# A change to a kernel

A Trainium2 kernel in Tile for eight cores. Each change is traced through the code before it is run; then its result is given, and at the end why.

## The inputs

From the reference program:

~~~python
D_MODEL = 1024
BATCH = 1
SEQ = 512
DEPTH = 2
N_MIXERS = 2
N_A_LAYERS = (DEPTH + 1) // 2
N_B_LAYERS = DEPTH // 2
DIL_CONFIGS = ((128, 1), (512, 4), (2048, 16))
N_GROUPS = len(DIL_CONFIGS)
A_HEADS = 8
A_HEAD_DIM = 128
A_WIDTH = A_HEADS * A_HEAD_DIM
A_QKV_COLS = 3 * N_GROUPS * A_WIDTH
B_HEADS = 8
Q_LORA = 256
KV_LORA = 128
NOPE_DIM = 128
ROPE_DIM = 64
V_DIM = 128
QK_DIM = NOPE_DIM + ROPE_DIM
B_IN_COLS = Q_LORA + KV_LORA + ROPE_DIM
D_FF = 4 * D_MODEL
ROPE_THETA = 10000.0
EPS = 1e-6
Q_BLOCK = 128
NEG_FILL = -1e30
kernel_name = "hybrid_dilated_mla_encoder"
_drawn_inputs = setup_float32
def setup_float32(seed: int = 0) -> dict:
    key = jax.random.key(0)
    ks = jax.random.split(key, 16)
    def w(k, shape, fan_in):
        return jax.random.normal(k, shape, jnp.float32) * (fan_in ** -0.5)
    def gain(k, shape):
        return 1.0 + 0.05 * jax.random.normal(k, shape, jnp.float32)
    return {
        "x": jax.random.normal(ks[0], (BATCH, SEQ, D_MODEL), jnp.float32),
        "norm_mix": gain(ks[1], (DEPTH, D_MODEL)),
        "norm_ffn": gain(ks[2], (DEPTH, D_MODEL)),
        "a_w_qkv": w(ks[3], (N_A_LAYERS, D_MODEL, A_QKV_COLS), D_MODEL),
        "a_q_gain": gain(ks[4], (N_A_LAYERS, N_GROUPS, A_HEAD_DIM)),
        "a_k_gain": gain(ks[5], (N_A_LAYERS, N_GROUPS, A_HEAD_DIM)),
        "a_w_o": w(ks[6], (N_A_LAYERS, A_WIDTH, D_MODEL), A_WIDTH),
        "b_w_in": w(ks[7], (N_B_LAYERS, D_MODEL, B_IN_COLS), D_MODEL),
        "b_q_a_gain": gain(ks[8], (N_B_LAYERS, Q_LORA)),
        "b_w_qb": w(ks[9], (N_B_LAYERS, Q_LORA, B_HEADS * QK_DIM), Q_LORA),
        "b_kv_a_gain": gain(ks[10], (N_B_LAYERS, KV_LORA)),
        "b_w_kvb": w(ks[11], (N_B_LAYERS, KV_LORA, B_HEADS * (NOPE_DIM + V_DIM)), KV_LORA),
        "b_q_gain": gain(ks[12], (N_B_LAYERS, QK_DIM)),
        "b_k_gain": gain(ks[13], (N_B_LAYERS, QK_DIM)),
        "b_w_o": w(ks[14], (N_B_LAYERS, B_HEADS * V_DIM, D_MODEL), B_HEADS * V_DIM),
        "ffn_w1": w(jax.random.fold_in(ks[15], 0), (DEPTH, D_MODEL, D_FF), D_MODEL),
        "ffn_w2": w(jax.random.fold_in(ks[15], 1), (DEPTH, D_FF, D_MODEL), D_FF),
    }
def setup_float32(seed=0):
    import zlib
    import numpy as np
    out = dict(_drawn_inputs(seed))
    spreads = {}
    factors = {'norm_mix': 3.711,
     'a_q_gain': 8.0,
     'a_k_gain': 8.0,
     'b_q_a_gain': 8.0,
     'b_kv_a_gain': 4.39,
     'b_q_gain': 8.0,
     'b_k_gain': 8.0}
    for name, (base, spread) in spreads.items():
        noise = np.random.default_rng([zlib.crc32(name.encode()), seed]).standard_normal(out[name].shape)
        drawn = base * np.exp(spread * noise) if base else spread * noise
        out[name] = __import__('jax').numpy.asarray(drawn.astype(out[name].dtype))
    for name, factor in factors.items():
        out[name] = (out[name] * factor).astype(out[name].dtype)
    return out
def setup_inputs():
    return {k: jnp.asarray(v).astype(jnp.bfloat16) for k, v in setup_float32(0).items()}
~~~

## The kernel

This version passes the check below. Parts that the changes do not touch are left out, as marked.

~~~python
import math
import ml_dtypes
import numpy as np
from concourse import bass, mybir
BF = mybir.dt.bfloat16
F16 = mybir.dt.float16
F32 = mybir.dt.float32
F32R = mybir.dt.float32r
ET = mybir.EngineType
ACTF = mybir.ActivationFunctionType
ALU = mybir.AluOpType
AX = mybir.AxisListType
S, D, P, NC = 512, 1024, 128, 8
EPS = 1e-6
NEG = -1e30
ALL8 = ("core_a", "core_b", "hbm")
G8 = [list(range(NC))]
# ... lines 18 to 24 left out
def _rope_tables(d):
# ... lines 26 to 29 left out
    s = np.concatenate([np.sin(ang), np.sin(ang)], -1).T
    return np.ascontiguousarray(c), np.ascontiguousarray(s)
def _consts():
    bf, f16 = ml_dtypes.bfloat16, np.float16
    p = np.arange(P)
    d = p[None] - p[:, None]
    m1 = np.where(np.abs(d) <= 64, 0.0, NEG)
    m2 = np.where(d % 4 == 0, 0.0, NEG)
    m0 = [np.where(np.abs(4 * d + e) <= 64, 0.0, NEG) for e in range(-3, 4)]
    c0 = np.eye(P).astype(bf)
    c1 = np.concatenate([m1, m2] + m0, 1).astype(bf)
    c128, s128 = _rope_tables(128)
    s128[0:64] *= -1.0
    c64, s64 = _rope_tables(64)
# ... lines 44 to 50 stand in the diff
    out = outs[0]
    c0, c1, cs, c2 = _consts()
    d_c0 = nc.inline_tensor(c0, name="c_0")
    d_c1 = nc.inline_tensor(c1, name="c_1")
    d_cs = nc.inline_tensor(cs, name="c_s")
    d_c2 = nc.inline_tensor(c2, name="c_2")
    mm = nc.tensor.matmul
    act = nc.scalar.activation
    V = nc.vector
    G = nc.gpsimd
    pid = nc.sync.partition_id()
    with tc.sbuf_pool(name="wp", bufs=1) as wp, tc.sbuf_pool(name="sb", bufs=2) as sb, tc.psum_pool(
        name="pp", bufs=8
    ) as pp, tc.manual_schedule(engines={ET.PE, ET.Activation, ET.DVE, ET.SP, ET.Pool}):
        dma = nc.sync.dma_start
        def ps(shape, dt=F32, name="ps"):
            return pp.tile(shape, dt, name=name, tag="ps")
# ... lines 68 to 73 left out
        eye_b = eye16[:]
# ... lines 75 to 79 left out
        NG = 45
# ... lines 81 to 96 left out
        t_cs = wp.tile([P, 1024], F32, name="t_cs")
# ... lines 98 to 111 left out
        dma(out=t_c1[:], in_=d_c1[:, :])
        for g in range(3):
            load_qkv(6 + g, 2, g)
        xo = wp.tile([64, D], BF, name="xo")
        dma(out=xo[:], in_=x2d[bass.ds(pid * 64, 64), :])
        def load_w(name, ap2d, kt, cols, tag=None, t=None, step=2):
            t = wp.tile([P, kt, cols], BF, name=name, tag=tag or name) if t is None else t
            src = ap2d.rearrange("(k p) c -> p k c", p=P)
            for k in range(0, kt, step):
                dma(out=t[:, k : k + step, :], in_=src[:, k : k + step, :])
            return t
        wo_a = load_w("wo_a", ins["a_w_o"][0], 8, D)
        w1 = [None, None]
        w2 = [None, None]
        w1[0] = load_w("w1_0", ins["ffn_w1"][0], 8, 512, step=4)
        w2[0] = load_w("w2_0", ins["ffn_w2"][0], 4, D)
        w_in = wp.tile([P, 8, 512], BF, name="w_in")
        dma(out=w_in[:, :, 0:448], in_=ins["b_w_in"][0].rearrange("(k p) c -> p k c", p=P))
        w_qb = wp.tile([P, 2, 256], BF, name="w_qb")
        dma(out=w_qb[:, :, 0:192], in_=ins["b_w_qb"][0].rearrange("(k p) c -> p k c", p=P))
# ... lines 132 to 140 stand in the diff
        zer = wp.tile([P, S], BF, name="zer")
        V.memset(zer[:], 0.0)
        def warm(n, cols=512):
            w_ = ps([P, S], name="warm")
            for _ in range(n):
# ... lines 146 to 152 stand in the diff
        warm(12)
        eye_r = wp.tile([P, P], F32R, name="eye_r")
        V.tensor_copy(eye_r[:], eye_b)
        eye_t = wp.tile([P, P], F16, name="eye_t")
        V.tensor_copy(eye_t[:], eye_b)
        eye_h = eye_t[:]
        def rsqrt(dst, src, scale, eps=True, name="lnv", bufs=2):
            n = src.shape[0]
            lnv = sb.tile(list(src.shape), F32, name=name, bufs=bufs)
            act(lnv[:], src, ACTF.Ln, bias=epsc[0:n, :] if eps else 0.0, scale=scale)
            act(dst, lnv[:], ACTF.Exp, scale=-0.5)
# ... lines 164 to 173 left out
        gt = wp.tile([P, NG], F32, name="gt")
# ... lines 175 to 210 left out
        def rope_in(n):
# ... lines 212 to 214 left out
            sq = sb.tile([P, S], F32R, name="sq", bufs=3)
            act(sq[:], pr[:], ACTF.Square)
            sw = sb.tile([P, S], F32, name="sw")
# ... lines 218 to 233 left out
        def head_ssq(n):
            c, g = units[n]
            sq = st[n]["sq"]
# ... lines 237 to 247 left out
        def head_rstd(n):
            c, g = units[n]
            pq = st[n]["pq"]
            if c == 1:
                rk = sb.tile([P, S], F32, name="rk")
# ... lines 253 to 310 left out
        def v_gemm(r):
# ... lines 312 to 320 left out
            dst = Vh[:, r].rearrange("p g d -> p (g d)")
# ... lines 322 to 326 left out
        def scores12(h):
            sp = ps([P, 2, 2, P], name="s12")
# ... lines 329 to 335 left out
        def scores0(r):
            sp = ps([P, 4, P], name="s0")
# ... lines 338 to 352 left out
        def weights(den):
            ds = sb.tile([P, 1], F32, name="ds")
            V.tensor_reduce(ds[:], den[:], AX.X, ALU.add)
            dg = sb.tile([P, P], F16, name="dg")
            rd = sb.tile([P, 1], F32, name="rd")
            V.reciprocal(rd[:], ds[:])
            V.tensor_scalar_mul(dg[:], eye_h, rd[:])
            return dg
        def transp(pb, dg):
            pta = ps([P, 4, P], name="pta")
            ptb = ps([P, 2, P], name="ptb")
            for c in range(6):
                mm(pta[:, c] if c < 4 else ptb[:, c - 4], pb[:, c], dg[:], start=True, stop=True)
            pts = sb.tile([P, 6, P], F16, name="pts", bufs=3)
# ... lines 367 to 373 stand in the diff
            if r % 2 == 0:
                po[h] = ps([P, 2, P], name="po")
            o = po[h][:, r % 2]
            for c in range(4):
                mm(o, Vh[:, c, 0, :], pts[:, c], start=(c == 0), stop=False)
# ... lines 379 to 389 stand in the diff
        head_ssq(5)
        head_rstd(5)
        V.tensor_scalar_mul(nrq3[:], rq3[:], -1.0)
        a0 = scores0(0)
        v_gemm(0)
        e0 = softmax(0, *a0)
        a1 = scores0(1)
        e1 = softmax(1, *a1)
        a2 = scores0(2)
        e2 = softmax(2, *a2)
        d0 = weights(e0[1])
        v_gemm(1)
        d1 = weights(e1[1])
        a3 = scores0(3)
        p0 = transp(e0[0], d0)
        v_gemm(2)
        e3 = softmax(3, *a3)
        d2 = weights(e2[1])
        p1 = transp(e1[0], d1)
        v_gemm(3)
        p2 = transp(e2[0], d2)
# ... lines 411 to 453 stand in the diff
                    b[f"yr{i}"] = t[:].rearrange("p (r f) -> p r f", r=NC)
                else:
                    b["yr3"] = t[:, 0:512].rearrange("p (r f) -> p r f", r=NC)
                    b["yr4"] = t[:, 512:1024].rearrange("p (r f) -> p r f", r=NC)
                b[f"t{i}"] = t
            if li:
                b["o"] = wp.tile([64, 8192], BF, name="xall", tag="wo_a")
# ... lines 461 to 717 stand in the diff
            V.tensor_reduce(m_[:], sps[i][:], AX.X, ALU.max)
            V.tensor_mul(nbs[:, i : i + 1], m_[:], nrqs[:, i : i + 1])
        def b_exp(i):
            pb = sb.tile([P, S], F16, name="pb", tag="pb0", bufs=4)
            dn = sb.tile([P, 1], F32, name="dn")
            act(pb[:], sps[i][:], ACTF.Exp, bias=nbs[:, i : i + 1], scale=rqs[:, i : i + 1], accum_out=dn[:])
            return pb, dn
        def b_diag(dn):
            rd = sb.tile([P, 1], F32, name="rd")
            V.reciprocal(rd[:], dn[:])
            dg = sb.tile([P, P], F16, name="dg")
            V.tensor_scalar_mul(dg[:], eye_h, rd[:])
            return dg
        def b_transp(pb, dg):
            pts = sb.tile([P, 4, P], F16, name="ptsb", tag="pts", bufs=3)
            halves = [ps([P, 2, P], name="pt") for _ in range(2)]
            for k in range(4):
                mm(halves[k // 2][:, k % 2], pb[:, k * P : (k + 1) * P], dg[:], start=True, stop=True)
# ... lines 736 to 784 stand in the diff
~~~

## The check

Each version is built for the chip and then run in the instruction-level simulator with its race detector on. The run must end, and the outputs must be finite and agree with the reference within bounds. A version can fail by a data race, a semaphore race, a deadlock, NaN or inf, wrong values, a read of memory that it has not written, or a refusal by the build. The simulator fills memory that was never written with NaN and refuses most reads of bytes that still belong to an earlier tile. Tile gives a tile its slot at its first write; tiles of one tag take their slots in the order in which the code first writes them, while other ready work may be reordered; a deadlock over slots is found when the kernel is built. The race detector takes semaphore waits and drains, with what follows from them, as order. Queue order serves between TensorE's matmuls and transposes, except in the row-tile case below; on another engine it does not order a compute instruction's write after an earlier compute instruction's read, whatever the distance. It also counts as data races, when nothing orders them, two engines on one PSUM bank and 32-partition quadrant, reads included; two matmuls from different row tiles of one tiling mode into one bank and quadrant; and two Pool instructions in which different Q7 cores both read or both write the same 16 partitions, the cores being counted from each operand's start partition. A wait on an engine's compute instruction covers its earlier compute instructions. Most reads of SBUF or PSUM bytes last written under another tensor's name are refused, padding included.

## Change 1, to the kernel above

~~~diff
--- before.py
+++ after.py
@@ -44,7 +44,11 @@
     cs = np.concatenate([c128, s128], 1).astype(np.float32)
     s64[0:32] *= -1.0
     e64 = np.concatenate([np.eye(64), np.eye(64)], 0)
-    c2 = np.concatenate([np.concatenate([c64, s64], 0), e64], 1).astype(f16)
+    n = np.arange(S).reshape(8, 16, 2, 2)
+    allt = n.transpose(2, 0, 3, 1).reshape(-1)
+    own = n.transpose(0, 2, 3, 1).reshape(-1)
+    cs_ = np.concatenate([c64, s64], 0)
+    c2 = np.concatenate([cs_[:, allt], cs_[:, own], e64], 1).astype(f16)
     return c0, c1, cs, c2
 def kernel(tc, ins, outs):
     nc = tc.nc
@@ -132,9 +136,9 @@
         w_kvb = load_w("w_kvb", ins["b_w_kvb"][0], 1, 256, step=1)
         t_c2 = wp.tile([P, 512 + 64], F16, name="t_c2")
         dma(out=t_c2[:, 0:512], in_=d_c2[:, 0:512])
-        dma(out=t_c2[:, 512:576], in_=d_c2[:, bass.ds(pid * 64, 64)])
+        dma(out=t_c2[:, 512:576], in_=d_c2[:, bass.ds(pid * 64 + 512, 64)])
         t_c3 = wp.tile([P, 64], F16, name="t_c3")
-        dma(out=t_c3[:], in_=d_c2[:, 512:576])
+        dma(out=t_c3[:], in_=d_c2[:, 1024:1088])
         cs64, cs_own, fold = t_c2[:, 0:512], t_c2[:, 512:576], t_c3[:]
         ones_b = wp.tile([P, P], BF, name="ones_b")
         V.memset(ones_b[:], 1.0)
@@ -146,7 +150,7 @@
                 mm(w_[:, 0:cols], ones_b[:], zer[:, 0:cols], start=True, stop=True)
         epsc = wp.tile([P, 1], F32, name="epsc")
         V.memset(epsc[:], EPS)
-        latm = wp.tile([P, 4, 64], F16, name="latm")
+        latm = wp.tile([P, 2, 4, 32], F16, name="latm")
         V.memset(latm[:], 0.0)
         ones_r = wp.tile([P, P], F32R, name="ones_r")
         V.tensor_copy(ones_r[:], ones_b[:])
@@ -367,7 +371,7 @@
             V.tensor_copy(pts[:, 0:4], pta[:])
             nc.scalar.copy(pts[:, 4:6], ptb[:])
             return pts
-        oT = wp.tile([P, S], F16, name="oT")
+        oT = [wp.tile([P, NC, 32], F16, name=f"oT{h}") for h in range(2)]
         po = [None, None]
         def pv_mm(r, pts):
             h = r // 2
@@ -379,11 +383,12 @@
             mm(o, Vh[:, r, 1, :], pts[:, 4], start=False, stop=False)
             mm(o, Vh[:, r, 2, :], pts[:, 5], start=False, stop=True)
             if r % 2 == 1:
-                dst = oT[:].rearrange("d (m r) -> d r m", r=4)[:, 2 * h : 2 * h + 2, :]
+                dst = oT[h][:].rearrange("d s (r m) -> d r s m", r=2)
+                src = po[h][:].rearrange("d r (s m) -> d r s m", s=NC)
                 if h:
-                    V.tensor_copy(dst, po[h][:])
+                    V.tensor_copy(dst, src)
                 else:
-                    nc.scalar.copy(dst, po[h][:])
+                    nc.scalar.copy(dst, src)
         nrq3 = wp.tile([P, 4, 3], F32, name="nrq3")
         scores12(0)
         scores12(1)
@@ -411,43 +416,21 @@
         d3 = weights(e3[1])
         pv_mm(0, p0)
         pv_mm(1, p1)
-        p3 = transp(e3[0], d3)
-        pv_mm(2, p2)
-        xoT = wp.tile([P, 8, 64], F32, name="xoT", tag="xoT")
-        tpo = ps([P, 8, 64], BF, name="tpo")
-        for k in range(8):
-            nc.tensor.transpose(tpo[:, k, :], xo[:, k * P : (k + 1) * P], eye_b[0:64, 0:64])
-        pv_mm(3, p3)
-        nc.scalar.copy(xoT[:], tpo[:])
         late = wp.tile([P, 16384], BF, name="late", tag="tW")
         lv = lambda o, k, c: late[:, o : o + k * c].rearrange("p (k c) -> p k c", k=k)
-        for w_, o in ((w_in, 384), (w_qb, 128)):
-            V.tensor_copy(w_[:, :, o + 64 : o + 96], w_[:, :, o + 32 : o + 64])
-            V.tensor_copy(w_[:, :, o + 96 : o + 128], w_[:, :, o : o + 32])
-        wq16 = wp.tile([P, 2, 256], F16, name="wq16")
-        for k in range(2):
-            V.tensor_scalar_mul(wq16[:, k, :], w_qb[:, k, :], gt[:, 38 + k : 39 + k])
-        wk16 = wp.tile([P, 256], F16, name="wk16")
-        V.tensor_scalar_mul(wk16[:], w_kvb[:, 0, :], gt[:, 40:41])
-        o256 = wp.tile([P, 2, P], BF, name="o256")
-        V.memset(o256[:, 0, :], 1.0 / 256)
-        V.memset(o256[:, 1, :], 1.0 / 128)
-        gr = wp.tile([P, 2], F32, name="gr")
-        V.tensor_copy(gr[0:64, :], gt[0:64, 43:45])
-        V.tensor_copy(gr[64:96, :], gt[32:64, 43:45])
-        V.tensor_copy(gr[96:128, :], gt[0:32, 43:45])
-        gqk = wp.tile([P, 1], F32, name="gqk")
-        V.tensor_mul(gqk[:], gt[:, 41:42], gt[:, 42:43])
         A2A, AG = "R p S f -> S p R f", "R p f -> S p R f"
         def send(cc, i, dst, src, kind):
             pat = {"rearrange": kind} if kind is A2A else {"repeat": kind}
             inc = cc.remote_dma_broadcast_einops(dst, src, remote_sem=cc.sems[i], **pat)
             cc.wait_inc(cc.sems[i], inc, acquire=[dst])
+        PIECES = ((0, (0, 1, 2, 3)), (0, (4, 5, 6, 7)), (1, (0, 1, 2, 3)), (1, (4, 5)), (1, (6, 7)))
+        hs = lambda h: slice(32 * h, 32 * h + 32)
         def buffers(li):
             dt = BF if li else F16
-            b = {"og": wp.tile([P, NC, 64], F16, name=f"og{li}", tag="og")}
-            for i in range(2):
-                b[f"xg{i}"] = wp.tile([P, 2, NC, P], dt, name=f"xg{li}_{i}", tag=f"B{i}")
+            b = {}
+            for h in range(2):
+                b[f"og{h}"] = wp.tile([P, NC, 32], F16, name=f"og{li}_{h}", tag=f"og{h}")
+                b[f"xg{h}"] = wp.tile([P, 2, NC, P], dt, name=f"xg{li}_{h}", tag=f"B{h}")
             for i in range(4):
                 t = wp.tile([P, 1024], dt, name=f"yr{li}_{i}", tag=("qT1", "kT1", "qT2", "kT2")[i])
                 if i < 3:
@@ -461,257 +444,318 @@
             else:
                 b["rb"] = wp.tile([P, NC, 64], F32, name="rb", tag="kT0")
             return b
-        def out_proj(cc, b, oT_, wo, resid, li):
-            og = b["og"]
-            send(cc, 0, og[:], oT_[:].rearrange("p (s f) -> p s f", s=NC), A2A)
-            warm(4)
-            x1 = wp.tile([P, 8, 64], F32, name=f"x1_{li}", tag="qT0")
-            sq = sb.tile([P, 8, 64], F32R, name="sqx", tag="u")
-            gx = wp.tile([P, 8, 64], BF if li else F16, name=f"gx{li}", tag="gx")
-            rg = sb.tile([P, 8, 64], F32, name="rg", tag="w")
-            g0 = 22 + 8 * li
-            V.tensor_mul(rg[:], resid[:], gt[:, g0 : g0 + 8].unsqueeze(2).to_broadcast([P, 8, 64]))
-            pys = [ps([P, 2, 64], name="py") for _ in range(4)]
-            for q in range(4):
-                sl = slice(2 * q, 2 * q + 2)
-                for f in range(2):
-                    ft = 2 * q + f
-                    for h in range(NC):
-                        mm(
-                            pys[q][:, f, :],
-                            wo[:, h, ft * P : (ft + 1) * P],
-                            og[:, h, :],
-                            start=(h == 0),
-                            stop=(h == NC - 1),
-                        )
-                for f in range(2):
-                    ft = 2 * q + f
-                    V.scalar_tensor_tensor(
-                        gx[:, ft], pys[q][:, f], gt[:, g0 + ft : g0 + ft + 1], rg[:, ft], ALU.mult, ALU.add
-                    )
-                send(cc, 1 + q, b[f"xg{q // 2}"][:, q % 2], gx[:, sl].rearrange("p k t -> p (k t)"), AG)
-                V.tensor_add(x1[:, sl], pys[q][:], resid[:, sl])
-                act(sq[:, sl], x1[:, sl], ACTF.Square)
-            r2 = wp.tile([P, 64], F32, name=f"r2_{li}")
-            def stats():
+        def bc(ap, n):
+            return ap.unsqueeze(2).to_broadcast([P, ap.shape[1], n])
+        class Mix:
+            def __init__(self, cc, b, oTs, wo, resid, li):
+                self.__dict__.update(cc=cc, b=b, oTs=oTs, wo=wo, resid=resid, li=li)
+                self.x1 = wp.tile([P, 8, 64], F32, name=f"x1_{li}", tag="qT0")
+                self.sq = sb.tile([P, 8, 64], BF, name="sqx", tag="u")
+                self.gx = wp.tile([P, 2, 8, 32], BF if li else F16, name=f"gx{li}", tag="gx")
+                self.r2 = wp.tile([P, 64], F32, name=f"r2_{li}")
+            def send_heads(self, h):
+                send(self.cc, h, self.b[f"og{h}"][:], self.oTs[h][:], A2A)
+            def proj(self, h):
+                b, li, x1 = self.b, self.li, self.x1
+                og, g0 = b[f"og{h}"], 22 + 8 * li
+                for q in range(2):
+                    sl = slice(4 * q, 4 * q + 4)
+                    py = ps([P, 4, 32], name="py")
+                    for f in range(4):
+                        ft = 4 * q + f
+                        for k in range(NC):
+                            mm(
+                                py[:, f, :],
+                                self.wo[:, k, ft * P : (ft + 1) * P],
+                                og[:, k, :],
+                                start=(k == 0),
+                                stop=(k == NC - 1),
+                            )
+                    V.tensor_add(x1[:, sl, hs(h)], py[:], self.resid[:, sl, hs(h)])
+                    gx = self.gx[:, h, sl]
+                    V.tensor_mul(gx, x1[:, sl, hs(h)], bc(gt[:, g0 + 4 * q : g0 + 4 * q + 4], 32))
+                    send(self.cc, 2 + 2 * h + q, b[f"xg{h}"][:, q], gx.rearrange("p k t -> p (k t)"), AG)
+                    act(self.sq[:, sl, hs(h)], x1[:, sl, hs(h)], ACTF.Square)
+            def stats(self):
+                r2, b = self.r2, self.b
                 pss = ps([P, 64], name="pss")
                 for k in range(8):
-                    mm(pss[:], ones_r[:], sq[:, k, :], start=(k == 0), stop=(k == 7))
-                if li:
+                    mm(pss[:], ones_b[:], self.sq[:, k, :], start=(k == 0), stop=(k == 7))
+                if self.li:
                     ms = sb.tile([P, 64], F32, name="ms")
                     V.tensor_scalar(ms[:], pss[:], 1.0 / D, EPS, ALU.mult, ALU.add)
                     V.reciprocal(r2[:], ms[:])
                 else:
                     rsqrt(r2[:], pss[:], 1.0 / D, name="ln64")
-                    send(cc, 5, b["rb"][:], r2[:], AG)
+                    send(self.cc, 6, b["rb"][:], r2[:], AG)
                     dma(out=gate[:, 0:8], in_=b["rb"][0:1, 0, 0:8])
-                    w1[1], w2[1] = ffn_loads()
-            return x1, r2, stats
-        def ffn(cc, b, li, sem0, on_reduced, x1, r2, stats):
-            dt = BF if li else F16
-            aT = wp.tile([P, 4, S], dt, name=f"aT{li}", tag="t_cs")
-            pas = [ps([P, NC, 64], name="pa") for _ in range(4)]
-            for step in ((0,), (1,), (2, 3)):
+                    w1[1] = load_w("", ins["ffn_w1"][1], 8, 512, t=lv(8192, 8, 512), step=4)
+                    w2[1] = load_w("", ins["ffn_w2"][1], 4, D, t=lv(12288, 4, D))
+        class Ffn:
+            def __init__(self, mix):
+                self.mix, self.li, self.cc, self.b = mix, mix.li, mix.cc, mix.b
+                li = self.li
+                self.dt = BF if li else F16
+                self.aT = wp.tile([P, 4, 2, 256], self.dt, name=f"aT{li}", tag="t_cs")
+                self.x2 = wp.tile([P, 8, 64], BF if li else F32, name=f"x2_{li}")
+                self.ypa = wp.tile([P, 4096], self.dt, name=f"yp{li}", tag="C8")
+                self.pa = {}
+            def up_mm(self, h, m, q):
+                if q == 0:
+                    self.pa[h, m] = ps([P, NC, 32], name="pa")
+                for k in range(4):
+                    mm(
+                        self.pa[h, m][:],
+                        w1[self.li][:, 4 * q + k, m * P : (m + 1) * P],
+                        self.b[f"xg{h}"][:, q, :, k * 32 : (k + 1) * 32],
+                        start=(q == 0 and k == 0),
+                        stop=(q == 1 and k == 3),
+                    )
+            def relu2(self, h, m):
+                li, pa = self.li, self.pa[h, m]
+                zr = sb.tile([P, NC, 32], self.dt if li else F32, name="zr", tag="sw")
+                at = self.aT[:, m, h].rearrange("p (r t) -> p r t", r=NC)
+                if li:
+                    act(zr[:], pa[:], ACTF.Relu)
+                    V.tensor_mul(at, zr[:], zr[:])
+                else:
+                    V.scalar_tensor_tensor(zr[:], pa[:], 0.0, self.b["rb"][:, :, hs(h)], ALU.max, ALU.mult)
+                    act(at, zr[:], ACTF.Square)
+            def up(self, after_first):
                 for m in range(4):
-                    for q in step:
-                        for k in range(2):
-                            mm(
-                                pas[m][:],
-                                w1[li][:, 2 * q + k, m * P : (m + 1) * P],
-                                b[f"xg{q // 2}"][:, q % 2, :, k * 64 : (k + 1) * 64],
-                                start=(q == 0 and k == 0),
-                                stop=(q == 3 and k == 1),
-                            )
-                    if step[0] < 2:
-                        if step[0] == 0 and m == 3:
-                            stats()
-                        continue
-                    zr = sb.tile([P, NC, 64], dt if li else F32, name="zr", tag="sw")
-                    at = aT[:, m, :].rearrange("p (r t) -> p r t", r=NC)
-                    for h in ((slice(0, 8),) if m < 3 else (slice(0, 4), slice(4, 8))):
-                        if li:
-                            act(zr[:, h], pas[m][:, h], ACTF.Relu)
-                            V.tensor_mul(at[:, h], zr[:, h], zr[:, h])
-                        else:
-                            V.scalar_tensor_tensor(zr[:, h], pas[m][:, h], 0.0, b["rb"][:, h], ALU.max, ALU.mult)
-                            act(at[:, h], zr[:, h], ACTF.Square)
-            x2 = wp.tile([P, 8, 64], BF if li else F32, name=f"x2_{li}")
-            ypa = wp.tile([P, 4096], dt, name=f"yp{li}", tag="C8")
-            def w2_ft(ft):
-                pc = [ft in p_ for p_ in PIECES].index(True)
-                n = len(PIECES[pc])
-                t = ft - PIECES[pc][0]
-                yp = ypa[:, 512 * PIECES[pc][0] : 512 * (PIECES[pc][0] + n)].rearrange(
-                    "p (s t f) -> p s t f", s=NC, t=n
-                )
-                py = ps([P, NC, 64], name="py")
+                    self.up_mm(0, m, 0)
+                after_first()
+                for h in range(2):
+                    for m in range(4):
+                        if h:
+                            self.up_mm(h, m, 0)
+                        self.up_mm(h, m, 1)
+                        self.relu2(h, m)
+            def down(self, h, ft):
+                pc = [h == p_[0] and ft in p_[1] for p_ in PIECES].index(True)
+                fts = PIECES[pc][1]
+                n, t = len(fts), ft - fts[0]
+                o = 2048 * h + 256 * fts[0]
+                yp = self.ypa[:, o : o + 256 * n].rearrange("p (s t f) -> p s t f", s=NC, t=n)
+                py = ps([P, NC, 32], name="py")
                 for k in range(4):
                     mm(
                         py[:].rearrange("p r t -> p (r t)"),
-                        w2[li][:, k, ft * P : (ft + 1) * P],
-                        aT[:, k, :],
+                        w2[self.li][:, k, ft * P : (ft + 1) * P],
+                        self.aT[:, k, h],
                         start=(k == 0),
                         stop=(k == 3),
                     )
-                nc.scalar.copy(yp[:, 0:4, t, :], py[:, 0:4])
-                V.tensor_copy(yp[:, 4:8, t, :], py[:, 4:8])
+                if ft % 2:
+                    V.tensor_copy(yp[:, :, t, :], py[:])
+                else:
+                    nc.scalar.copy(yp[:, :, t, :], py[:])
                 if t == n - 1:
-                    send(cc, sem0 + pc, b[f"yr{pc}"], yp.rearrange("p s t f -> p s (t f)"), A2A)
-            def reduce_piece(pc):
-                n = len(PIECES[pc])
-                pz = ps([P, n, 64], name="pz")
+                    send(self.cc, 7 + pc, self.b[f"yr{pc}"], yp.rearrange("p s t f -> p s (t f)"), A2A)
+            def reduce(self, pc):
+                h, fts = PIECES[pc]
+                n = len(fts)
+                pz = ps([P, n, 32], name="pz")
                 for r in range(NC):
                     mm(
                         pz[:].rearrange("p t f -> p (t f)"),
-                        eye_b if li else eye_h,
-                        b[f"yr{pc}"][:, r, :],
+                        eye_b if self.li else eye_h,
+                        self.b[f"yr{pc}"][:, r, :],
                         start=(r == 0),
                         stop=(r == NC - 1),
                     )
-                sl = slice(PIECES[pc][0], PIECES[pc][0] + n)
-                if li:
-                    tt = sb.tile([P, 2, 64], F32, name="tt")
-                    V.tensor_mul(tt[:, 0:n], pz[:], r2[:].unsqueeze(1).to_broadcast([P, n, 64]))
-                    V.tensor_add(x2[:, sl, :], tt[:, 0:n], x1[:, sl, :])
+                sl = slice(fts[0], fts[0] + n)
+                x1, x2 = self.mix.x1[:, sl, hs(h)], self.x2[:, sl, hs(h)]
+                if self.li:
+                    tt = sb.tile([P, 4, 32], F32, name="tt")
+                    r2 = self.mix.r2[:, hs(h)].unsqueeze(1).to_broadcast([P, n, 32])
+                    V.tensor_mul(tt[:, 0:n], pz[:], r2)
+                    V.tensor_add(x2, tt[:, 0:n], x1)
                 else:
-                    V.tensor_add(x2[:, sl, :], pz[:], x1[:, sl, :])
-                return on_reduced(x2, PIECES[pc], pc)
-            for ft in range(5):
-                w2_ft(ft)
-            f0 = reduce_piece(0)
-            w2_ft(5)
-            f0()
-            w2_ft(6)
-            f1 = reduce_piece(1)
-            w2_ft(7)
-            f1()
-            for pc in (2, 3, 4):
-                reduce_piece(pc)()
-            return x2
-        PIECES = ((0, 1), (2, 3), (4, 5), (6,), (7,))
+                    V.tensor_add(x2, pz[:], x1)
         outs_of = lambda b: [t[:] for k, t in b.items() if not k.startswith("yr")]
         b0 = buffers(0)
-        lat = wp.tile([P, NC, 256], F16, name="lat")
-        with tc.collective(replica_groups=G8, shared_outs=outs_of(b0), sems=11) as cc:
-            x1, r2, stats = out_proj(cc, b0, oT, wo_a, xoT, 0)
-            warm(5)
-            ffn_loads = lambda: (load_w("", ins["ffn_w1"][1], 8, 512, t=lv(8192, 8, 512), step=4),
-                                 load_w("", ins["ffn_w2"][1], 4, D, t=lv(12288, 4, D)))
-            gate = wp.tile([1, 16], F32, name="gate")
+        gate = wp.tile([1, 16], F32, name="gate")
+        lat = [wp.tile([P, NC, 128], F16, name=f"lat{h}") for h in range(2)]
+        with tc.collective(replica_groups=G8, shared_outs=outs_of(b0) + [t[:] for t in lat], sems=14) as cc:
+            send(cc, 0, b0["og0"][:], oT[0][:], A2A)
+            p3 = transp(e3[0], d3)
+            pv_mm(2, p2)
+            xoT = wp.tile([P, 8, 64], F32, name="xoT", tag="xoT")
+            tpo = ps([P, 8, 64], BF, name="tpo")
+            for k in range(8):
+                nc.tensor.transpose(tpo[:, k, :], xo[:, k * P : (k + 1) * P], eye_b[0:64, 0:64])
+            pv_mm(3, p3)
+            nc.scalar.copy(
+                xoT[:].rearrange("p k (r m) -> p k r m", r=4), tpo[:].rearrange("p k (m r) -> p k r m", r=4)
+            )
+            mix = Mix(cc, b0, oT, wo_a, xoT, 0)
+            mix.send_heads(1)
+            mix.proj(0)
+            warm(2)
+            mix.proj(1)
+            ffn = Ffn(mix)
+            warm(2)
+            ffn.up(mix.stats)
+            for w_, o in ((w_in, 384), (w_qb, 128)):
+                V.tensor_copy(w_[:, :, o + 64 : o + 96], w_[:, :, o + 32 : o + 64])
+                V.tensor_copy(w_[:, :, o + 96 : o + 128], w_[:, :, o : o + 32])
+            wq16 = wp.tile([P, 2, 256], F16, name="wq16")
+            for k in range(2):
+                V.tensor_scalar_mul(wq16[:, k, :], w_qb[:, k, :], gt[:, 38 + k : 39 + k])
+            wk16 = wp.tile([P, 256], F16, name="wk16")
+            V.tensor_scalar_mul(wk16[:], w_kvb[:, 0, :], gt[:, 40:41])
+            o256 = wp.tile([P, 2, P], BF, name="o256")
+            V.memset(o256[:, 0, :], 1.0 / 256)
+            V.memset(o256[:, 1, :], 1.0 / 128)
+            gr = wp.tile([P, 2], F32, name="gr")
+            V.tensor_copy(gr[0:64, :], gt[0:64, 43:45])
+            V.tensor_copy(gr[64:96, :], gt[32:64, 43:45])
+            V.tensor_copy(gr[96:128, :], gt[0:32, 43:45])
+            gqk = wp.tile([P, 1], F32, name="gqk")
+            V.tensor_mul(gqk[:], gt[:, 41:42], gt[:, 42:43])
+            x2 = ffn.x2
             gx2 = wp.tile([P, 8, 64], F16, name="gx2")
-            sq2 = sb.tile([P, 8, 64], F32R, name="sqx", tag="u")
-            late_ps = {}
-            def lat_piece(x2, fts, pc):
+            sq2 = sb.tile([P, 8, 64], BF, name="sqx", tag="u")
+            lps = [None, None]
+            def lat_in(pc):
+                h, fts = PIECES[pc]
                 a, n = fts[0], len(fts)
-                sl = slice(a, a + n)
-                V.tensor_mul(
-                    gx2[:, sl], x2[:, sl], gt[:, 8 + a : 8 + a + n].unsqueeze(2).to_broadcast([P, n, 64])
-                )
-                act(sq2[:, sl], x2[:, sl], ACTF.Square)
-                def on_pe():
-                    if pc == 0:
-                        late_ps["pss"] = ps([P, 64], name="pss")
-                        late_ps["pl"] = ps([P, 4, 64], name="pl")
-                    for k in fts:
-                        for t in range(4):
-                            mm(
-                                late_ps["pl"][:, t, :],
-                                w_in[:, k, t * P : (t + 1) * P],
-                                gx2[:, k, :],
-                                start=(k == 0 and t == 0),
-                                stop=(k == 7 and t == 3),
-                                skip_group_check=True,
-                            )
-                        mm(late_ps["pss"][:], ones_r[:], sq2[:, k, :], start=(k == 0), stop=(k == 7))
-                return on_pe
-            x2 = ffn(cc, b0, 0, 6, lat_piece, x1, r2, stats)
-        pss, pl = late_ps["pss"], late_ps["pl"]
-        with tc.collective(replica_groups=G8, shared_outs=[lat[:]], sems=1) as cc:
-            sql = sb.tile([P, 3, 64], BF, name="sql")
-            act(sql[:], pl[:, 0:3, :], ACTF.Square)
-            pn = ps([P, 3, 64], name="pn")
-            for c in range(2):
-                mm(pn[:, c, :], o256[:, 0, :], sql[:, 0, :], start=True, stop=False)
-                mm(pn[:, c, :], o256[:, 0, :], sql[:, 1, :], start=False, stop=True)
-            mm(pn[:, 2, :], o256[:, 1, :], sql[:, 2, :], start=True, stop=True)
-            me = wp.tile([P, 64], F32, name="me")
-            V.tensor_scalar(me[:], pss[:], EPS / D, EPS * EPS, ALU.mult, ALU.add)
-            kt_ = sb.tile([P, 64], F16, name="kt_")
-            V.scalar_tensor_tensor(kt_[:], pl[:, 3, :], gr[:, 1:2], cs_own, ALU.mult, ALU.mult)
-            pkr = ps([64, 64], name="pkr")
-            mm(pkr[:], fold, kt_[:], start=True, stop=True)
-            rx2 = wp.tile([P, 64], F32, name="rx2")
-            rsqrt(rx2[:], pss[:], 1.0 / D, name="ln64")
-            vl = sb.tile([P, 3, 64], F32, name="vl")
-            V.tensor_add(vl[:], pn[:], me[:].unsqueeze(1).to_broadcast([P, 3, 64]))
-            lnl = sb.tile([P, 3, 64], F32, name="lnl")
-            act(lnl[:], vl[:], ACTF.Ln)
-            rl = sb.tile([P, 3, 64], F32, name="rl")
-            act(rl[:], lnl[:], ACTF.Exp, scale=-0.5)
-            V.tensor_mul(latm[0:64, 3, :], pkr[:], rx2[0:64, :])
-            V.tensor_mul(latm[64:128, 3, :], pl[0:64, 3, :], rx2[0:64, :])
-            V.tensor_mul(latm[:, 0:3, :], pl[:, 0:3, :], rl[:])
-            send(cc, 0, lat[:], latm[:].rearrange("p k t -> p (k t)"), AG)
-            warm(10)
-        dma(out=gate[:, 8:12].bitcast(F16), in_=lat[0:1, 0, 0:8])
+                xs_ = x2[:, a : a + n, hs(h)]
+                V.tensor_mul(gx2[:, a : a + n, hs(h)], xs_, bc(gt[:, 8 + a : 8 + a + n], 32))
+                act(sq2[:, a : a + n, hs(h)], xs_, ACTF.Square)
+            def lat_mm(pc):
+                h, fts = PIECES[pc]
+                if fts[0] == 0:
+                    lps[h] = (ps([P, 32], name="pss"), ps([P, 4, 32], name="pl"))
+                pss, pl = lps[h]
+                for k in fts:
+                    for t in range(4):
+                        mm(
+                            pl[:, t, :],
+                            w_in[:, k, t * P : (t + 1) * P],
+                            gx2[:, k, hs(h)],
+                            start=(k == 0 and t == 0),
+                            stop=(k == 7 and t == 3),
+                            skip_group_check=True,
+                        )
+                    mm(pss[:], ones_b[:], sq2[:, k, hs(h)], start=(k == 0), stop=(k == 7))
+            def lat_chain(h):
+                pss, pl = lps[h]
+                own = cs_own[:, hs(h)]
+                sql = sb.tile([P, 3, 32], BF, name="sql")
+                act(sql[:], pl[:, 0:3, :], ACTF.Square)
+                kt_ = sb.tile([P, 32], F16, name="kt_")
+                V.scalar_tensor_tensor(kt_[:], pl[:, 3, :], gr[:, 1:2], own, ALU.mult, ALU.mult)
+                me = sb.tile([P, 32], F32, name="me")
+                V.tensor_scalar(me[:], pss[:], EPS / D, EPS * EPS, ALU.mult, ALU.add)
+                rx2 = sb.tile([P, 32], F32, name="rx2")
+                rsqrt(rx2[:], pss[:], 1.0 / D, name="ln32")
+                yield
+                pn = ps([P, 3, 32], name="pn")
+                for c in range(2):
+                    mm(pn[:, c, :], o256[:, 0, :], sql[:, 0, :], start=True, stop=False)
+                    mm(pn[:, c, :], o256[:, 0, :], sql[:, 1, :], start=False, stop=True)
+                mm(pn[:, 2, :], o256[:, 1, :], sql[:, 2, :], start=True, stop=True)
+                pkr = ps([64, 32], name="pkr")
+                mm(pkr[:], fold, kt_[:], start=True, stop=True)
+                vl = sb.tile([P, 3, 32], F32, name="vl")
+                V.tensor_add(vl[:], pn[:], me[:].unsqueeze(1).to_broadcast([P, 3, 32]))
+                lnl = sb.tile([P, 3, 32], F32, name="lnl")
+                act(lnl[:], vl[:], ACTF.Ln)
+                rl = sb.tile([P, 3, 32], F32, name="rl")
+                act(rl[:], lnl[:], ACTF.Exp, scale=-0.5)
+                lm_ = latm[:, h]
+                V.tensor_mul(lm_[0:64, 3, :], pkr[:], rx2[0:64, :])
+                V.tensor_mul(lm_[64:128, 3, :], pl[0:64, 3, :], rx2[0:64, :])
+                V.tensor_mul(lm_[:, 0:3, :], pl[:, 0:3, :], rl[:])
+                send(cc, 12 + h, lat[h][:], lm_.rearrange("p k t -> p (k t)"), AG)
+            for ft in range(8):
+                ffn.down(0, ft)
+            ffn.down(1, 0)
+            ffn.reduce(0)
+            lat_in(0)
+            ffn.down(1, 1)
+            ffn.down(1, 2)
+            lat_mm(0)
+            ffn.down(1, 3)
+            ffn.down(1, 4)
+            ffn.reduce(1)
+            lat_in(1)
+            ffn.down(1, 5)
+            ffn.down(1, 6)
+            lat_mm(1)
+            ca = lat_chain(0)
+            next(ca)
+            ffn.down(1, 7)
+            for _ in ca:
+                pass
+            for pc in (2, 3, 4):
+                ffn.reduce(pc)
+                lat_in(pc)
+                lat_mm(pc)
+            for _ in lat_chain(1):
+                pass
+        dma(out=gate[:, 8:12].bitcast(F16), in_=lat[1][0:1, 0, 0:8])
         wo_b = load_w("", ins["b_w_o"][0], 8, D, t=lv(0, 8, D))
-        def latt(t, a=0, n=P):
-            return lat[a:n, :, t * 64 : (t + 1) * 64]
         sc1 = 1.0 / math.sqrt(192.0)
         f3 = lambda ap: ap.rearrange("p (r t) -> p r t", r=NC)
-        sqk = sb.tile([P, 2, S], BF, name="sqk", tag="sq", bufs=3)
-        V.tensor_mul(f3(sqk[64:128, 1, :]), latt(3, 64), latt(3, 64))
-        pkn = ps([P, S], name="pkn")
-        mm(f3(pkn[:]), wk16[:, 0:128], latt(2), start=True, stop=True)
-        act(sqk[:, 0, :], pkn[:], ACTF.Square)
-        pqn = ps([P, S], name="pqn")
-        pqr = ps([P, S], name="pqr")
-        for k in range(2):
-            mm(f3(pqn[:]), wq16[:, k, 0:128], latt(k), start=(k == 0), stop=(k == 1))
-        pk = ps([P, S], name="pk")
-        mm(pk[:], ones_b[64:128, :], sqk[64:128, 1, :], start=True, stop=False)
-        mm(pk[:], ones_b[:], sqk[:, 0, :], start=False, stop=True)
-        for k in range(2):
-            mm(f3(pqr[:]), wq16[:, k, 128:256], latt(k), start=(k == 0), stop=(k == 1))
-        sqq = sb.tile([P, 2, S], BF, name="sqq", tag="sq", bufs=3)
-        rkb = sb.tile([P, S], F32, name="rkb", tag="rk")
-        rsqrt(rkb[:], pk[:], 1.0 / 192, name="lnk", bufs=1)
+        kn = wp.tile([P, S], F16, name="kn")
+        krr = wp.tile([P, S], F16, name="krr")
         qn = wp.tile([P, S], F16, name="qn")
-        V.tensor_copy(qn[:], pqn[:])
         qr = wp.tile([P, S], F16, name="qr")
-        V.scalar_tensor_tensor(qr[:], pqr[:], gr[:, 0:1], cs64, ALU.mult, ALU.mult)
-        G.tensor_mul(sqq[:, 0, :], qn[:], qn[:])
-        act(sqq[0:64, 1, :], pqr[0:64, :], ACTF.Square)
-        pvv = ps([P, 4, P], name="pvv")
-        for r in range(NC):
-            h0 = 64 * (r % 2)
-            mm(pvv[h0 : h0 + 64, r // 2, :], lat[:, r, 128:192], wk16[:, 128:256], start=True, stop=True)
         Vb = wp.tile([P, 4, P], F16, name="Vb")
-        kn = wp.tile([P, S], F16, name="kn")
-        V.scalar_tensor_tensor(kn[:], pkn[:], gqk[:], rkb[:], ALU.mult, ALU.mult)
-        krr = wp.tile([P, S], F16, name="krr")
-        G.tensor_mul(f3(krr[64:128, :]), latt(3, 0, 64), f3(rkb[0:64, :]))
-        V.tensor_mul(f3(krr[0:64, :]), latt(3, 0, 64), f3(rkb[0:64, :]))
-        pqq = ps([P, 4], name="pqq")
-        for i in range(4):
-            cs = slice(i * P, (i + 1) * P)
-            mm(pqq[:, i : i + 1], sqq[:, 0, cs], ones_b[:, 0:1], start=True, stop=False)
-            mm(pqq[:, i : i + 1], sqq[0:64, 1, cs], ones_b[0:64, 0:1], start=False, stop=True)
-        rqb = wp.tile([P, 4], F32, name="rqb")
-        rsqrt(rqb[:], pqq[:], 1.0 / 192, name="lnq")
         rqs = wp.tile([P, 4], F32, name="rqsb")
-        V.tensor_scalar_mul(rqs[:], rqb[:], sc1)
         nrqs = wp.tile([P, 4], F32, name="nrqsb")
-        V.tensor_scalar_mul(nrqs[:], rqb[:], -sc1)
-        nc.scalar.copy(Vb[:], pvv[:])
-        oTb = wp.tile([P, S], F16, name="oTb", tag="oT")
-        sps = []
-        def b_scores(i, j):
-            for t in (i, j):
-                sps.append(ps([P, S], name="sp"))
-                mm(sps[t][:], qn[:, t * P : (t + 1) * P], kn[:], start=True, stop=False)
-            for t in (i, j):
-                mm(sps[t][:], qr[:, t * P : (t + 1) * P], krr[:], start=False, stop=True)
+        sps = [None] * 4
+        def head_half(h):
+            T = slice(256 * h, 256 * h + 256)
+            latt = lambda c, a=0, n=P: lat[h][a:n, :, 32 * c : 32 * c + 32]
+            sqk = sb.tile([P, 2, 256], BF, name="sqk", tag="sq", bufs=3)
+            V.tensor_mul(f3(sqk[64:128, 1, :]), latt(3, 64), latt(3, 64))
+            pkn = ps([P, 256], name="pkn")
+            mm(f3(pkn[:]), wk16[:, 0:128], latt(2), start=True, stop=True)
+            act(sqk[:, 0, :], pkn[:], ACTF.Square)
+            pqn = ps([P, 256], name="pqn")
+            pqr = ps([P, 256], name="pqr")
+            for k in range(2):
+                mm(f3(pqn[:]), wq16[:, k, 0:128], latt(k), start=(k == 0), stop=(k == 1))
+            for k in range(2):
+                mm(f3(pqr[:]), wq16[:, k, 128:256], latt(k), start=(k == 0), stop=(k == 1))
+            pk = ps([P, 256], name="pk")
+            mm(pk[:], ones_b[64:128, :], sqk[64:128, 1, :], start=True, stop=False)
+            mm(pk[:], ones_b[:], sqk[:, 0, :], start=False, stop=True)
+            pvv = ps([P, 2, P], name="pvv")
+            for j in range(2):
+                mm(pvv[:, j, :], lat[h][:, 4 * j : 4 * j + 4, 64:96], wk16[:, 128:256], start=True, stop=True)
+            rkb = sb.tile([P, 256], F32, name="rkb", tag="rk")
+            rsqrt(rkb[:], pk[:], 1.0 / 192, name="lnk", bufs=1)
+            V.tensor_copy(qn[:, T], pqn[:])
+            V.scalar_tensor_tensor(qr[:, T], pqr[:], gr[:, 0:1], cs64[:, T], ALU.mult, ALU.mult)
+            sqq = sb.tile([P, 2, 256], BF, name="sqq", tag="sq", bufs=3)
+            G.tensor_mul(sqq[:, 0, :], qn[:, T], qn[:, T])
+            act(sqq[0:64, 1, :], pqr[0:64, :], ACTF.Square)
+            V.scalar_tensor_tensor(kn[:, T], pkn[:], gqk[:], rkb[:], ALU.mult, ALU.mult)
+            G.tensor_mul(f3(krr[64:128, T]), latt(3, 0, 64), f3(rkb[0:64, :]))
+            V.tensor_mul(f3(krr[0:64, T]), latt(3, 0, 64), f3(rkb[0:64, :]))
+            nc.scalar.copy(Vb[:, 2 * h : 2 * h + 2, :], pvv[:])
+            pqq = ps([P, 2], name="pqq")
+            for i in range(2):
+                cs = slice(i * P, (i + 1) * P)
+                mm(pqq[:, i : i + 1], sqq[:, 0, cs], ones_b[:, 0:1], start=True, stop=False)
+                mm(pqq[:, i : i + 1], sqq[0:64, 1, cs], ones_b[0:64, 0:1], start=False, stop=True)
+            rqb = sb.tile([P, 2], F32, name="rqb")
+            rsqrt(rqb[:], pqq[:], 1.0 / 192, name="lnq")
+            V.tensor_scalar_mul(rqs[:, 2 * h : 2 * h + 2], rqb[:], sc1)
+            V.tensor_scalar_mul(nrqs[:, 2 * h : 2 * h + 2], rqb[:], -sc1)
+        def b_scores(tiles, k):
+            K = slice(256 * k, 256 * k + 256)
+            for t in tiles:
+                if sps[t] is None:
+                    sps[t] = ps([P, S], name="sp")
+                cols = slice(t * P, (t + 1) * P)
+                mm(sps[t][:, K], qn[:, cols], kn[:, K], start=True, stop=False)
+                mm(sps[t][:, K], qr[:, cols], krr[:, K], start=False, stop=True)
         nbs = wp.tile([P, 4], F32, name="nbs")
         def b_max(i):
             m_ = sb.tile([P, 1], F32, name="mx")
@@ -736,49 +780,80 @@
             nc.scalar.copy(pts[:, 0:2], halves[0][:])
             V.tensor_copy(pts[:, 2:4], halves[1][:])
             return pts
+        oTb = [wp.tile([P, NC, 32], F16, name=f"oTb{h}", tag=f"oT{h}") for h in range(2)]
         def b_pv(i, pts):
             po2 = ps([P, P], name="po2")
             for k in range(4):
                 mm(po2[:], Vb[:, k, :], pts[:, k, :], start=(k == 0), stop=(k == 3))
-            nc.scalar.copy(oTb[:, i * P : (i + 1) * P], po2[:])
-        b_scores(0, 1)
-        b_scores(2, 3)
-        b_max(0)
-        e0, n0 = b_exp(0)
-        b_max(1)
-        e1, n1 = b_exp(1)
-        b_max(2)
-        e2, n2 = b_exp(2)
-        d0 = b_diag(n0)
-        b_max(3)
-        d1 = b_diag(n1)
-        t0 = b_transp(e0, d0)
-        e3, n3 = b_exp(3)
-        d2 = b_diag(n2)
-        t1 = b_transp(e1, d1)
-        b_pv(0, t0)
-        d3 = b_diag(n3)
-        t2 = b_transp(e2, d2)
-        b_pv(1, t1)
-        t3 = b_transp(e3, d3)
-        b_pv(2, t2)
-        b_pv(3, t3)
+            j = 4 * (i % 2)
+            nc.scalar.copy(oTb[i // 2][:, j : j + 4, :], po2[:].rearrange("p (s t) -> p s t", s=4))
+        warm(2)
+        head_half(0)
+        b_scores((0, 1), 0)
+        warm(4)
+        head_half(1)
+        b_scores((0, 1), 1)
+        b_scores((2, 3), 0)
+        b_scores((2, 3), 1)
         b1 = buffers(1)
-        with tc.collective(replica_groups=G8, shared_outs=outs_of(b1), sems=15) as cc:
-            x3, r2, stats = out_proj(cc, b1, oTb, wo_b, x2, 1)
-            warm(5)
+        with tc.collective(replica_groups=G8, shared_outs=outs_of(b1), sems=17) as cc:
+            b_max(0)
+            e0, n0 = b_exp(0)
+            b_max(1)
+            e1, n1 = b_exp(1)
+            b_max(2)
+            e2, n2 = b_exp(2)
+            d0 = b_diag(n0)
+            d1 = b_diag(n1)
+            t0 = b_transp(e0, d0)
+            b_max(3)
+            t1 = b_transp(e1, d1)
+            b_pv(0, t0)
+            d2 = b_diag(n2)
+            e3, n3 = b_exp(3)
+            b_pv(1, t1)
+            mix = Mix(cc, b1, oTb, wo_b, x2, 1)
+            mix.send_heads(0)
+            t2 = b_transp(e2, d2)
+            d3 = b_diag(n3)
+            t3 = b_transp(e3, d3)
+            b_pv(2, t2)
+            b_pv(3, t3)
+            mix.send_heads(1)
+            mix.proj(0)
+            warm(2)
+            mix.proj(1)
+            ffn = Ffn(mix)
+            warm(2)
+            ffn.up(mix.stats)
             xs = wp.tile([64, D], BF, name="xs", tag="xo")
-            dst = out[0].rearrange("(r a) f -> a r f", r=NC)
-            def out_piece(x4, fts, pc):
-                def on_pe():
-                    n = len(fts)
-                    pf = ps([64, n, P], BF, name="pf")
-                    for k in range(n):
-                        nc.tensor.transpose(pf[:, k, :], x4[:, fts[k], :], eye_b)
-                    cols = slice(128 * fts[0], 128 * (fts[0] + n))
-                    nc.scalar.copy(xs[:, cols], pf[:].rearrange("p k f -> p (k f)"))
-                    o = b1["o"][:, 1024 * fts[0] : 1024 * (fts[0] + n)].rearrange("p (r f) -> p r f", r=NC)
-                    send(cc, 10 + pc, o, xs[:, cols], AG)
-                    dma(out=dst[:, :, cols], in_=o)
-                return on_pe
-            ffn(cc, b1, 1, 5, out_piece, x3, r2, stats)
+            dst = out[0].rearrange("(s m h r) f -> h r m s f", s=NC, m=16, h=2, r=2)
+            x4 = ffn.x2
+            def out_send(pc):
+                h, fts = PIECES[pc]
+                n = len(fts)
+                pf = ps([32, n, P], BF, name="pf")
+                for k in range(n):
+                    nc.tensor.transpose(pf[:, k, :], x4[:, fts[k], hs(h)], eye_b)
+                cols = slice(128 * fts[0], 128 * (fts[0] + n))
+                nc.scalar.copy(xs[hs(h), cols], pf[:].rearrange("p k f -> p (k f)"))
+                o = b1["o"][hs(h), 1024 * fts[0] : 1024 * (fts[0] + n)].rearrange("p (r f) -> p r f", r=NC)
+                send(cc, 12 + pc, o, xs[hs(h), cols], AG)
+                for r in range(2):
+                    dma(out=dst[h, r, :, :, cols], in_=o[16 * r : 16 * r + 16])
+            for ft in range(8):
+                ffn.down(0, ft)
+            ffn.down(1, 0)
+            ffn.reduce(0)
+            for ft in (1, 2, 3):
+                ffn.down(1, ft)
+            out_send(0)
+            ffn.down(1, 4)
+            ffn.down(1, 5)
+            ffn.reduce(1)
+            ffn.down(1, 6)
+            ffn.down(1, 7)
+            out_send(1)
+            for pc in (2, 3, 4):
+                ffn.reduce(pc)
+                out_send(pc)
~~~

### Trace

1. The diff in order.
 - `_consts`: `c2` grows to 512+512+64 = 1088 columns, permuted by `allt` and `own`.
 - Loads: `t_c2[:, 512:576]` from `pid * 64 + 512`; `t_c3` from 1024:1088.
 - `latm` becomes [P,2,4,32]; `oT` becomes two [P,8,32] tiles; the `pv_mm` evacuation is permuted.
 - Tail of layer A's attention: the last `transp`, `pv_mm(2)`, `pv_mm(3)` and the weight preparation move inside the first collective.
 - `buffers`: tags `og0`, `og1`, and `xg{h}` on `B{h}`.
 - `Mix` and `Ffn` work in halves of 32 tokens; `PIECES` is recut; semaphores are renumbered to 14 and 17; the `lat` collective is merged.
 - Layer B: `head_half`, `b_scores` by key halves, `oTb` as two tiles.
 - Output: `out_send` with 32-row transposes and two DMAs per piece.

2. Token order. Does every permutation agree? `po[h]` covers r = 2h and 2h+1, token n = 4M + r with M = 16s + m. So n = 64s + 4m + 2h + r', which is `reshape(8, 16, 2, 2)` as (s,m,h,r'). `oT[h]` holds, per s, position 16r' + m. `allt` is (h,s,r',m), column 256h + 32s + 16r' + m; `own` is (s,h,r',m), and core 7 reads 960:1024. `xoT` uses `(r m)` with r = 2h + r', giving 32h + 16r' + m. The output puts row 16r' + m of half h at `dst[h, r, :, :, cols]` in (m,s,f) order, and `o[16 * r : 16 * r + 16]` has the same order. All agree.

3. Semaphores of the first collective: heads 0 and 1; gx sends `2 + 2 * h + q` give 2 to 5; `rb` 6; pieces 7 to 11; lat 12 and 13. That is 14, each used once. The second: 0, 1, 2 to 5, 7 to 11, then `12 + pc` up to 16, within 17; index 6 is unused. No semaphore serves two sends within a collective.

4. Shapes of the sends. `gx[:, h, sl]` is [P,4,32], 128 elements, into `xg{h}[:, q]` of [P,8,128]. `up_mm` reads `k*32` slices with weight tile 4q+k. Pieces have 128,128,128,64,64 elements per source; `yr0` to `yr2` are [P,8,128], `yr3` and `yr4` [P,8,64]. `yp` offsets: first 0, middle 2048, last 2048+1536 = 3584, ending at 4096. Every element of each destination is filled by the eight sources.

5. Do moved uses precede their writers? `w_in` padding 448:512 is written after `ffn.up` and first read in `lat_mm(0)`. `wq16` follows its `w_qb` copies; `gr`, `o256` precede `lat_chain`; `gqk` precedes `head_half`. `gate` is allocated before `stats` writes it. `latm` rows 0:64 and 64:128 of k = 3 and all of k = 0..2 are written before each send. `lat[h]` is acquired by the send's wait.

6. PSUM slots, eight. In `ffn.up`, four `pa` of half 0 plus `pss` are 5; half 1's tiles follow the releases by `relu2`. During down, `pss`/`pl` of half 0 plus one `py` or `pz`, then `pn` and `pkr`: at most about 5 or 6. In `head_half(1)`: `sps` 0 and 1, then `pkn`, `pqn`, `pqr`, `pk`, `pvv` make 7; `pqq` is written after the last reads of those five in the code. In the softmax, four `sps`, two `pt` and one `po2` make 7. Under the manual order each engine finds its slot released by earlier instructions. The build has no slot cycle here.

7. PSUM accumulation. `sps[t][:, K]` starts twice in one bank. The Trainium skill's PSUM page says that a `first_mm` matmul clears bits of the bank, not data; group K0 has ended before K1 starts, and nothing adds to K0 afterwards. `pl` starts only at k = 0, t = 0, so t = 1..3 overwrite on cleared bits and add from k = 1. `pn` closes each column group before the next start. `pss` and `pl` are separate tiles, so separate banks.

8. Could splitting `lat_chain` around `yield` read too early? `lat_mm(1)` ends with k = 7 and precedes `next(ca)`. `ffn.down(1, 7)` runs between and takes its own PSUM tile. `sql`, `kt_`, `me`, `rx2` have two buffers and the second chain starts after the first ends.

9. New operands. `pvv` takes a stationary `lat[h][:, 4*j : 4*j+4, 64:96]`, [128,4,32], 128 columns in two free dims. The Trainium skill's SBUF page gives an operand step/count pairs along the partition, so it is encodable; whether the builder takes a 3-D stationary view is in no printed line. `pf` is [32,n,128] BF from BF `x4`, dtype kept, 1024 bytes at n = 4, and even unit-step runs. ScalarE moves it from partitions 0–31 to 32–63, quadrant-aligned. DMAs take 16 partitions at 16 or 48. `xoT`'s strided bf16 read of PSUM is a read, element-aligned. `sq` is BF with `ones_b` BF.

10. Pool. `sqq` halves use cores on their own partitions. `krr[64:128, T]` from partition-0 operands maps cores 0–3 to 64–127 in both calls, on disjoint columns, and its reads of `rkb[0:64]` use the same cores. The `kn`, `qn`, `krr` halves are disjoint by T. VectorE writes `krr[0:64]`, disjoint from Pool's rows. Neither the two `sqq` calls nor the two `krr` calls collide among themselves.

11. Buffer reuse with the earlier collective. `qT1`…`kT2`, `kT0` were last read by scores, all issued before entry; what moved inside reads `e3`, `d3`, `p2`, `Vh`, `xo`. The earlier tenants of `B0`, `B1` and `C8` stand in left-out lines; `C8` is written only in `down`, after `pv_mm(3)`. The printed lines show no tenant that would hold entry. `p3` takes the `pts` slot of `p0`, read by `pv_mm(0)` before. `xall` takes `wo_a` after layer A's `proj`; `xs` takes `xo` after `tpo`. `og1_{h}` follows `og0_{h}`.

12. Does `stats` stall SP for ever? It sends `rb`, then the gate DMA waits for all cores' `rb`; every core sends before it waits, in the same order. `rb` is first read in `relu2`, after `stats`.

13. Space: `oT`, `og`, `lat`, `latm` keep their totals; `gx0` and `gx1` no longer share a tag, about 1024 bytes more; several `sb` tiles shrink. Growth is small.

14. Values: `gx` is now x1·g, equal to the former py·g + resid·g. `sq` in BF adds rounding that averages over 1024 terms. `r2` is delayed to `rb` as before.

15. Weighing. No certain fault came up. The riskiest new accesses are the 3-D stationary operand of `pvv` and the earlier collective entry with hidden tenants of `B0` and `B1`. For the slot tags printed, the last readers precede entry, and `send`'s `acquire=[dst]` orders each remote write before its reader. The forecast is a pass, with the remainder on the build and on a race in the merged collective.

Verdict before the run: it passes the check (chance of passing: 75 in 100).

### Result

The version was refused by the build.

~~~text
AssertionError: matmul: the stationary operand (lhsT) lowers to [[1024, 128], [128, 4], [1, 32]], which must be a [K, M] pattern with exactly one free dimension (got 3 dims including the partition dim); slice or rearrange lhsT so its free dims merge (the compiler back end: "RHS AP can only have one free dimension")
~~~

## Trying a fix

The refused pattern is the stationary operand of `pvv` in `head_half`, `lat[h][:, 4 * j : 4 * j + 4, 64:96]`. A row of `lat[h]` is NC * 128 = 1024 elements, hence `[1024, 128]`; four sources lie 128 apart, hence `[128, 4]`; each gives 32 columns, hence `[1, 32]`. As 128 is not 32, the two free dims cannot merge. The former line took one source of 64 tokens; the change joined four sources in one matmul. Step 9 left open whether the builder takes it. The repair can supply 128 adjacent columns in the order source, token. Packing `latt(2)` into a tile does so and keeps two full-width matmuls; `latt` as a moving operand may stay 3-D, as before. No other printed stationary view has two unmergeable free dims.

~~~diff
--- before.py
+++ after.py
@@ -726,7 +726,9 @@
             mm(pk[:], ones_b[64:128, :], sqk[64:128, 1, :], start=True, stop=False)
             mm(pk[:], ones_b[:], sqk[:, 0, :], start=False, stop=True)
+            lvt = sb.tile([P, 256], F16, name="lvt", tag="sq", bufs=3)
+            V.tensor_copy(f3(lvt[:]), latt(2))
             pvv = ps([P, 2, P], name="pvv")
             for j in range(2):
-                mm(pvv[:, j, :], lat[h][:, 4 * j : 4 * j + 4, 64:96], wk16[:, 128:256], start=True, stop=True)
+                mm(pvv[:, j, :], lvt[:, j * P : (j + 1) * P], wk16[:, 128:256], start=True, stop=True)
             rkb = sb.tile([P, 256], F32, name="rkb", tag="rk")
             rsqrt(rkb[:], pk[:], 1.0 / 192, name="lnk", bufs=1)
~~~

Each `lvt` slice is now one run of 128 columns, with tokens in the order that `kn` uses. The tile shares tag `sq`, so space does not grow; three tiles per half fit its three buffers, and each slot's earlier readers come before in the code. VectorE writes all 256 columns that TensorE reads. The remaining risk is a second fault behind the refusal, in the merged collective, its slots or the new output DMAs. Chance of passing: 70 in 100.

The patched version passed the check.

The run confirms that the stationary view was the only cause of the refusal and that no other fault lay behind it for the check; the patched version was not run on a chip. The patch cures the fault for the check. It adds a VectorE copy per half, for which `pvv` waits, and half 1's `sqk` now reuses half 0's slot. The removed loop over `r`, one source per product, points to another repair.

## Why change 1 failed

The deciding rule comes from the build's message: a stationary operand is a [K, M] pattern with exactly one free dimension. A moving operand may have two, and the passing code keeps such views. Before the change the loop over `r` gave the stationary side 64 adjacent columns of one source, so the larger step between sources never entered the pattern.

On a chip. The build refuses this version, so no program exists and nothing reaches a chip.

The trace in hindsight. Step 9 reached the right operand and let it go: "The Trainium skill's SBUF page gives an operand step/count pairs along the partition, so it is encodable". That page describes operands in general; it was stretched into a licence for the stationary side. The step also counted "128 columns in two free dims" without asking whether they merge.

The printed code pointed the other way. The removed block looped over `r` with `lat[:, r, 128:192]`, and stationary operands such as `wk16[:, 0:128]`, `o256[:, 0, :]` and `pb[:, k * P : (k + 1) * P]` in `b_transp` have one free dim. That contrast marked the new operand as unusual, although it does not by itself state the rule.

Step 15 named this operand as a riskiest access and still forecast a pass. In the patched version the rest of the change passed the check, so the doubt about the merged collective did not come true there.

Two side statements of the trace are false, though neither bears on the refusal. Step 12 says that `rb` is first read in `relu2`, but the gate DMA inside `stats` reads `b["rb"][0:1, 0, 0:8]` before that. Step 13 says that `gx0` and `gx1` no longer share a tag, but `Mix` still gives both `tag="gx"`, so the 1024 bytes of growth that it counts do not arise.

To carry over. When a change regroups a matmul, write the stationary operand as step and count pairs and check that its free dims merge into one; a moving operand with two free dims in the same code does not show that the stationary side accepts them.
